# Transformer layer: feed-forward blocks, MLA and differential attention, layer norms

A Trainium2 kernel in Tile, and a series of changes to it. Each change is traced through the code, then its result is given.

Weights and the inputs of the projections are split into a rounded high part by `S.copy` and a remainder by `V.tensor_tensor`, and `triple` accumulates three matmuls for each product in PSUM banks of tag `mm`, in `Sliced` also of tag `tr`. `project` cuts a product into units of two k-tiles: `load` fills a `raw` tile, `prep` splits it into a ring pair, and the products for the two token halves follow, `b = 1` one unit behind once `lag[0]` is 1. `later` queues work on a heap ordered by step and then by queueing order; a step is one unit. `turn` transposes rows: `V.transpose` into a `blocks` tile, DMAs to DRAM, a DMA into a `turned` tile, and a copy or a `put` some steps later. Tracked tile accesses give the semaphores, and the slots of each tag (`act` 41, `tmp` 6, `mm` 5, `raw` 4) are handed out in the order of first writes in code.

## The inputs

The reference program's inputs, by name, type and shape:

~~~text
x: float32 [1, 256, 2048]
positions: int32 [1, 256]
ln1_g: float32 [1, 2048]
ln1_b: float32 [1, 2048]
ffn1_w_gate: float32 [1, 2048, 5632]
ffn1_w_up: float32 [1, 2048, 5632]
ffn1_w_down: float32 [1, 5632, 2048]
w_in: float32 [1, 2048, 8256]
mla_q_norm_g: float32 [1, 512]
mla_w_uq: float32 [1, 512, 1536]
mla_kv_norm_g: float32 [1, 512]
mla_w_uk: float32 [1, 512, 1024]
mla_w_uv: float32 [1, 512, 1024]
diff_lambda_q1: float32 [1, 128]
diff_lambda_k1: float32 [1, 128]
diff_lambda_q2: float32 [1, 128]
diff_lambda_k2: float32 [1, 128]
diff_subln_g: float32 [1, 256]
w_branch_mla: float32 [1, 1024, 2048]
w_branch_diff: float32 [1, 1024, 2048]
w_out: float32 [1, 2048, 2048]
ln2_g: float32 [1, 2048]
ln2_b: float32 [1, 2048]
ffn2_w_gate: float32 [1, 2048, 5632]
ffn2_w_up: float32 [1, 2048, 5632]
ffn2_w_down: float32 [1, 5632, 2048]
ln3_g: float32 [1, 2048]
ln3_b: float32 [1, 2048]
~~~

## The kernel

This version passes the check below. Parts that the changes do not touch are left out, as marked.

~~~python
import heapq
import math
from collections import deque
from contextlib import ExitStack, nullcontext
import concourse.bass as bass
import concourse.tile as tile
from concourse import mybir
from concourse.masks import make_identity
from concourse._compat import with_exitstack
F32 = mybir.dt.float32
F32R = mybir.dt.float32r
I32 = mybir.dt.int32
AF = mybir.ActivationFunctionType
ALU = mybir.AluOpType
AX = mybir.AxisListType
P = 128
T = 256
D = 2048
DFF = 5632
KD = D // P
KF = DFF // P
RANK = 512
ROPE = 64
HALF = ROPE // 2
MH = 8
DH = 4
DV = 256
G = 2
SLOTS = 41
LAG = 5
WARM = 12
ALPHA = 2.0 ** 0.25
LN_EPS = 1e-5
RMS_EPS = 1e-6
LAMBDA_INIT = 0.8 - 0.6 * math.exp(-0.0)
MLA_SCALE = 192 ** -0.5
DIFF_SCALE = 128 ** -0.5
SLOPES = [2.0 ** (-2.0 * (h + 1)) for h in range(DH)]
NEG = -3.0e38
MAGIC = 12582912.0
INV_2PI = 0.15915494309189535
HALF_PI = math.pi / 2.0
PI_LO = 3.1415925
# ... lines 44 to 52 left out
def layer_kernel(ctx: ExitStack, tc: tile.TileContext, a: dict, out: bass.AP):
    nc = tc.nc
    V, S, GP, PE = nc.vector, nc.scalar, nc.gpsimd, nc.tensor
    const = ctx.enter_context(tc.tile_pool(name="const", bufs=1))
    wpool = ctx.enter_context(tc.tile_pool(name="wpool", bufs=1))
    apool = ctx.enter_context(tc.tile_pool(name="apool", bufs=1))
    small = ctx.enter_context(tc.tile_pool(name="small", bufs=1))
    psum = ctx.enter_context(tc.tile_pool(name="psum", bufs=1, space=bass.MemoryType.PSUM))
    uid = [0]
    def nm(s):
        uid[0] += 1
        return f"{s}_{uid[0]}"
    def act_tile(shape, dt=F32, name="act"):
        return apool.tile(shape, dt, tag="act", name=nm(name), bufs=SLOTS)
    def tmp_tile(shape, name="tmp", dt=F32):
        return small.tile(shape, dt, tag="tmp", name=nm(name), bufs=6)
    def sm(n, name="sm", dt=F32):
        return small.tile([P, n], dt, tag="sm", name=nm(name), bufs=24)
    def mm_bank(name="mm"):
        return psum.tile([P, 512], F32, tag="mm", name=nm(name), bufs=5)
    def tr_bank(name="tr"):
        return psum.tile([P, 512], F32, tag="tr", name=nm(name), bufs=3)
    ident = const.tile([P, P], F32, name="ident")
    make_identity(nc, ident)
    warm = tr_bank()
    zero = const.tile([P, P], F32, name="zero")
    V.memset(zero, 0.0)
    for i in range(WARM):
        PE.matmul(warm[:, 0:P], zero, zero, start=True, stop=True)
    todo = []
    step = [0]
    def later(n, fn):
        uid[0] += 1
        heapq.heappush(todo, (step[0] + n, uid[0], fn))
    def tick():
        step[0] += 1
        while todo and todo[0][0] <= step[0]:
            heapq.heappop(todo)[2]()
    def flush():
        while todo:
            heapq.heappop(todo)[2]()
    class Acts:
        def __init__(self, k, name, kept=()):
# ... lines 96 to 101 left out
            self.raws = {}
        def raw(self, q, b):
            if q not in self.raws:
                self.raws[q] = act_tile([P, 2, 512], F32, self.name + "raw")
            return self.raws[q][:, b, :]
        def quad(self, q, b):
# ... lines 108 to 111 left out
            return hi[:, o:o + 4, :], lo[:, o:o + 4, :]
        def put(self, q, b, src, i0=0, n=4):
            hi, lo = self.quad(q, b)
            hi, lo = hi[:, i0:i0 + n, :], lo[:, i0:i0 + n, :]
            if len(src.shape) == 4:
                hi, lo = (v.rearrange("p k (i c) -> p k i c", i=4) for v in (hi, lo))
            self.made[q, b] = split(hi, lo, src)
            self.cast[q, b] = cast[0]
            self.ready.update((4 * q + i0 + i, b) for i in range(n))
        def at(self, which, k, b):
            assert (k, b) in self.ready, (self.name, k, b)
            return self.tiles[k // 8, b][which][:, k % 8, :]
    cast, lows, fetched, turned_out = [None], [None], [None], [None]
    def split(hi, lo, src):
        cast[0] = S.copy(hi, src)
        lows[0] = V.tensor_tensor(out=lo, in0=src, in1=hi.bitcast(F32), op=ALU.subtract)
        return lows[0]
# ... lines 129 to 132 left out
    def set_ring(n):
        while len(ring) > n:
            ring.pop(0)
        while len(ring) < n:
            ring.insert(0, [act_tile([P, 1024], F32R, "wring") for _ in range(2)])
    def catch_up(n):
        while len(behind) > n:
            behind.popleft()()
# ... lines 141 to 156 left out
    def look(n_loaded, n_prepared):
        ahead[:] = [n_loaded, n_prepared]
        advance(n_loaded, n_prepared)
    def unit(load, prep, now, later_on=None):
        if load is not None:
            load()
        loaded.append((prep, now, later_on))
        advance(*ahead)
    def next_pair():
        assert len(ring) > len(prepared) + lag[0], (len(ring), len(prepared), lag[0])
        catch_up(len(ring) - 1)
        pair = ring.pop(0)
        ring.append(pair)
        return pair
    def triple(o, xh, xl, wh, wl, first, last, again=False):
        PE.matmul(o, xh, wh, start=first, stop=False, skip_group_check=again)
        PE.matmul(o, xh, wl, start=False, stop=False, skip_group_check=again)
        PE.matmul(o, xl, wh, start=False, stop=last, skip_group_check=again)
    def project(w, x, k_tiles, width, done, k0=0, hook=None, between=None, norm=None, free=(3, 7)):
        banks = [None, None]
        units = k_tiles // G
        def products(b, j, pair):
            if j == 0:
                banks[b] = mm_bank()
            o = banks[b][:, :width]
            wh, wl = pair
            for g in range(G):
                k = j * G + g
                xk = k0 + k
                triple(o, x.at(0, xk, b), x.at(1, xk, b), wh[:, g, :], wl[:, g, :], k == 0, k == k_tiles - 1)
            if j == units - 1:
                done(b, banks[b])
        def one(j):
            st = {}
            parts = [slice(i * width, (i + 1) * width) for i in range(G)] if between is not None and j == 0 else [slice(0, G * width)]
            def load():
                st["raw"] = wpool.tile([P, G * width], F32, tag="raw", name=nm("raw"), bufs=4)
                for c in parts:
                    fetched[0] = nc.sync.dma_start(st["raw"][:, c], w[j][:, c])
            def prep():
                pair = [t[:, :G * width] for t in next_pair()]
                waits = ()
                if norm is not None and j >= free[0]:
                    if j >= free[1]:
                        waits = norm.applied[1], norm.root[1]
                    else:
                        waits = norm.x.made[0, 0], norm.root[0] if j == free[0] else norm.x.cast[0, 0]
                with ExitStack() as stack:
                    for i in waits:
                        stack.enter_context(tc.issue_after(i.ins))
                    for c in parts:
                        split(*(t[:, c] for t in pair), st["raw"][:, c])
                st["pair"] = [t.rearrange("p (g n) -> p g n", g=G) for t in pair]
            def second():
                if between is not None:
                    between(j)
                products(1, j, st["pair"])
            return load, prep, lambda: products(0, j, st["pair"]), second
        for j in range(units):
            if hook is not None:
                hook(j)
            unit(*one(j))
    FORMS = (1, 2, 3, 4, 5, 6, 7)
    class Seven:
        def __init__(self, raws, order=None, plain=None):
            self.raws, self.order, self.plain = raws, order, plain
            self.at_ = {}
            self.steps = [self.sums, lambda: self.pair(self.fa, 5, 6), lambda: self.pair(self.fb, 7, 3),
                          self.as_is, self.minus]
# ... lines 226 to 231 left out
        def sums(self):
# ... lines 233 to 235 left out
            for out, in0, in1 in ((self.fa[:, 0, :], a1, c1), (self.fb[:, 0, :], a1, a0),
                                  (self.fa[:, 1, :], a0, self.fa[:, 0, :]), (self.fb[:, 1, :], c0, self.fa[:, 1, :])):
                V.tensor_tensor(out=out, in0=in0, in1=in1, op=ALU.subtract)
        def pair(self, src, p0, p1):
            hi, lo = (act_tile([P, 2, 512], F32R, "xs") for _ in range(2))
            if self.order is None:
# ... lines 242 to 261 left out
        def __init__(self, x, q):
            self.at_ = {}
            self.x, self.q = x, q
# ... lines 265 to 284 left out
    line = []
    def behind_split(n):
        return tc.issue_after(line[-n].ins) if len(line) >= n else nullcontext()
    def split_in_line(strict, *a):
        with behind_split(1) if strict else nullcontext():
            line.append(split(*a))
    class Hybrid:
        def __init__(self, x, seven, k_tiles, small=False, extra=None, early=()):
            line.clear()
            self.x, self.seven, self.k_tiles, self.small, self.extra = x, seven, k_tiles, small, extra
# ... lines 295 to 305 left out
        def share(self):
            self.raws["21"] = self.raws["12"]
            self.shared = True
        def group(self, w0, w1, done, wide=False, seeded=False, gates=False):
# ... lines 310 to 312 left out
            R = self.raws
# ... lines 314 to 323 left out
            def bank(n):
                first = n not in banks
                if first:
                    banks[n] = mm_bank()
                return banks[n], first
            def begin():
                S.mul(bank("Y")[0], banks["X"], -1.0)
# ... lines 331 to 340 left out
            def seventh(p, s):
# ... lines 342 to 344 left out
                def load():
                    if s < 2 and load_block in there:
                        return
                    nc.sync.dma_start(R[load_block][s], source(load_block, s))
                def prep():
                    t = R[src][s]
                    last = None
                    if add is not None and (small or p != 7):
                        for i in {0: (0,), 1: tuple(range(1, end_s + 1)), 2: ()}[s]:
                            with nullcontext() if small else behind_split(s + 1):
                                last = V.tensor_tensor(out=R[src][i], in0=R[src][i], in1=R[add[1]][i], op=ALU.add)
                    if not small and p == 6:
                        nc.gpsimd.dma_start(R["12"][s], source("22", s), accum_op=ALU.add)
                    pair = [v[:, :tiles * 512] for v in next_pair()]
                    with tc.issue_after(last.ins) if last is not None and not small else nullcontext():
                        split_in_line(not small, *pair, t)
                    st["pair"] = [v.rearrange("p (g n) -> p g n", g=tiles) for v in pair]
                def now():
# ... lines 363 to 370 left out
                               s == end_s and g == tiles - 1 and p in stops, b in "XZ" or seeded)
                    if s == end_s and p in after:
                        after[p]()
                unit(load if load_block else None, prep, now)
            def plain(n, j, last=False):
                w = (w0, w1)[n]
                names = (("Y", "W"), ("Z", "X"))[n]
                st = {}
                def load():
                    st["raw"] = wpool.tile([P, 1024], F32, tag="raw", name=nm("raw"), bufs=4)
                    fetched[0] = nc.sync.dma_start(st["raw"], w[j])
                def prep():
                    pair = next_pair()
                    split_in_line(not small, *pair, st["raw"])
                    st["pair"] = [v.rearrange("p (g n) -> p g n", g=G) for v in pair]
                def now():
                    wh, wl = st["pair"]
                    for b in range(2):
                        o, first = bank(names[b])
                        for g in range(G):
                            k = 2 * j + g
                            triple(o, self.x.at(0, k, b), self.x.at(1, k, b), wh[:, g, :], wl[:, g, :],
                                   first and g == 0, last and g == 1, n == 1 or seeded)
                    if last:
                        with behind_split(1) if gates else nullcontext():
                            done(1, 0, banks["Z"], n2, ALU.add)
                            done(1, 1, banks["X"], q5, ALU.add)
                unit(load, prep, now)
# ... lines 399 to 414 left out
    class QuadForms:
        def __init__(self, spare):
            self.at_ = {}
            self.spare = spare
        def take(self, *forms):
# ... lines 420 to 427 left out
            return t[:, 0, :len(forms)], t[:, 1, :len(forms)]
        def steps(self, raw):
            def part(which, b):
                return turned(raw()[:, b, :])[:, 2 * which:2 * which + 2]
            def view(t):
                return t.rearrange("p (k i c) -> p k i c", k=2, i=4)
            def one():
                hi, lo = self.take(1)
                split(view(hi[:, 0]), view(lo[:, 0]), part(0, 0))
# ... lines 437 to 442 left out
            def first():
                split(*self.take(5, 6), self.fa)
            def second():
                split(*self.take(7, 3), self.fb)
            def as_is():
                hi, lo = self.take(2, 4)
                for b in range(2):
                    split(view(hi[:, b]), view(lo[:, b]), part(1, b))
            return [one, sums, first, second, as_is]
    class Sliced:
        def __init__(self, at):
            self.at = at
            self.R = {n: act_tile([P, 1024], F32, "sraw") for n in ("11", "12", "22")}
            self.reads = {n: 0 for n in self.R}
        def run(self, w0, w1, units, forms, fold, done, calls, tail=0):
            R = self.R
# ... lines 459 to 465 left out
            for u in units:
                if len(u) == 3:
                    key = plan[u[1]][3]
                    total[key] = total.get(key, 0) + 2
            def sums(key):
                bank = banks[key]
                if key == "A":
# ... lines 473 to 478 left out
                else:
# ... lines 480 to 483 left out
                    else:
                        fold(0, 1, n, -1.0)
                        fold(1, 1, n, 1.0)
            def add(key, xh, xl, wh, wl):
                if key not in banks:
                    banks[key] = tr_bank() if key in ("B", "C", "D") else mm_bank()
                    seen[key] = 0
                seen[key] += 1
                last = seen[key] == total[key]
                triple(banks[key], xh, xl, wh, wl, seen[key] == 1, last)
                if last:
                    if key in keys:
                        done(*key, banks[key])
                    else:
                        sums(key)
            held = {}
            def product(q, p):
                load_block, src, other, key = plan[p]
                st = {}
                def load():
                    w = (w0, w1)[load_block[1] == "2"]
                    j = 2 * q + (load_block[0] == "2")
                    if load_block == "21":
                        held["21"] = wpool.tile([P, 1024], F32, tag="raw", name=nm("raw"), bufs=4)
                        nc.sync.dma_start(held["21"], w[j])
                    else:
                        assert self.reads[load_block] == 0, (q, p, self.reads)
                        self.reads[load_block] = uses[load_block]
                        nc.sync.dma_start(R[load_block], w[j])
                def prep():
                    t = held["21"] if src == "21" else R[src]
                    if other is not None:
                        V.tensor_tensor(out=t, in0=t, in1=held["21"] if other == "21" else R[other], op=ALU.add)
                    for name in (src, other):
                        if name in R:
                            self.reads[name] -= 1
                    pair = next_pair()
                    split(*pair, t)
                    st["pair"] = [v.rearrange("p (g n) -> p g n", g=G) for v in pair]
                def now():
                    wh, wl = st["pair"]
                    xh, xl = forms[q].at_[p]
                    for g in range(G):
                        add(key, xh[:, g, :], xl[:, g, :], wh[:, g, :], wl[:, g, :])
                unit(load if load_block else None, prep, now)
            def plain(n, j, apart):
                st = {}
                def load():
                    st["raw"] = wpool.tile([P, 1024], F32, tag="raw", name=nm("raw"), bufs=4)
                    fetched[0] = nc.sync.dma_start(st["raw"], (w0, w1)[n][j])
                def prep():
                    pair = next_pair()
                    split(*pair, st["raw"])
                    st["pair"] = [v.rearrange("p (g n) -> p g n", g=G) for v in pair]
                def half(b):
                    wh, wl = st["pair"]
                    for g in range(G):
                        k = 2 * j + g
                        add((n, b), self.at(0, k, b), self.at(1, k, b), wh[:, g, :], wl[:, g, :])
                def both():
                    half(0)
                    half(1)
                if apart:
                    unit(load, prep, lambda: half(0), lambda: half(1))
                else:
                    unit(load, prep, both)
            for i, u in enumerate(units):
                for fn in calls.get(i, ()):
                    fn()
                if len(u) == 3:
                    product(*u[:2])
                else:
                    plain(*u, i >= len(units) - tail)
    def rows_to_quad(src, b, x, q, gain=None, shift=None, shared=False):
        t = tr_bank()
        for i in range(4):
# ... lines 560 to 575 left out
    def rstd(v, eps, n, between=None, root=None):
# ... lines 577 to 597 left out
        return f
    def turn_out(row, to):
        t = tmp_tile([P, 512], "blocks")
        V.transpose(t, row)
        for i in range(4):
            turned_out[0] = nc.gpsimd.dma_start(to.rearrange("(g r) (i f) -> i r g f", g=4, i=4)[i],
                                t[32 * i:32 * (i + 1), :].rearrange("r (g f) -> r g f", g=4))
    def turned(v):
        return v.rearrange("p (i k c) -> p k i c", i=4, k=4)
    def turn(row, use, wait, more, roomy=False):
        to = dram.tile([P, 512], F32, name=nm("turn"))
        turn_out(row, to)
        def back():
            t = act_tile([P, 512], F32, "turned") if roomy else tmp_tile([P, 512], "turned")
            nc.gpsimd.dma_start(t, to)
            later(more, lambda: use(turned(t)))
        later(wait, back)
    def turn_to_quad(row, b, x, q, wait, more):
        turn(row, lambda t: x.put(q, b, t), wait, more, True)
    def turn_to_cols(row, dst, b, wait, more):
        turn(row, lambda t: S.copy(dst[:, :, b * P:(b + 1) * P].rearrange("p k (i c) -> p k i c", i=4), t), wait, more)
    class LayerNorm:
        def __init__(self, scale, residual, g, bt, each, x=None, cols=None, at=((0, 2, 4, 6), (8, 11, 14, 17)), ahead=None, pending=None, due=(), past=None):
            self.scale = scale
            self.ahead = ahead
            self.x = x
            self.cols = None
            if cols is not None:
                t = tmp_tile([P, 2, KD], "cols")
                nc.gpsimd.dma_start(t.rearrange("p a k -> p (a k)"), cols)
                self.cols = [t[:, i, :] for i in range(2)]
            self.each = each
# ... lines 630 to 643 left out
            def gained(c):
                v = [tmp_tile([P, 512], "gp") for _ in range(2)]
                for t, src in zip(v, pending):
                    with tc.issue_after(fetched[0].ins):
                        nc.sync.dma_start(t, src[0:1, c * 512:(c + 1) * 512].partition_broadcast(P))
                def use(b):
                    z = self.z[b][c // 2][:, (c % 2) * 512:(c % 2) * 512 + 512]
                    with tc.issue_after((past() if past is not None and c == 0 else lows[0]).ins):
                        V.tensor_tensor(out=z, in0=z, in1=v[0], op=ALU.mult)
                    V.tensor_tensor(out=z, in0=z, in1=v[1], op=ALU.add)
                    S.mul(z, z, ALPHA)
# ... lines 655 to 658 left out
            def vector(i, h):
                t = self.gb[i][h] = act_tile([P, 1024], F32, "gb")
                nc.gpsimd.dma_start(t, (g, bt)[i][0:1, h * 1024:(h + 1) * 1024].partition_broadcast(P))
# ... lines 662 to 665 left out
            self.stats = [small.tile([P, 4, 6], F32, tag="bn", name=nm("bn"), bufs=4) for _ in range(2)]
        def fold(self, c, b, bank, sign):
            z = self.z[b][c // 2][:, (c % 2) * 512:(c % 2) * 512 + 512]
            V.scalar_tensor_tensor(out=z, in0=bank, scalar=sign * self.scale, in1=z, op0=ALU.mult, op1=ALU.add)
        def evac(self, c, b, bank):
            def root_table():
                with tc.issue_after(cast[0].ins):
                    S.activation(sm(1, "sq"), zero[:, 0:1], AF.Sqrt)
# ... lines 674 to 690 left out
            def count():
                V.bn_stats(self.stats[b][:, c, :], z)
                self.counted[b] += 1
# ... lines 694 to 701 left out
                def center(c):
                    V.scalar_tensor_tensor(out=zs[c], in0=zs[c], scalar=mv[:, 0:1], in1=gs[c],
                                           op0=ALU.subtract, op1=ALU.mult)
# ... lines 705 to 719 left out
    def ffn(n, x, wgu, wdn, residual, g, bt, each, first=None, between=None, nxt=None, cols=None, norm=None, pending=None):
        hb = {}
        hT = dram.tile([KF // 4, 2, P, 512], F32, name=f"hT{n}")
        def put_h(b, q):
            with behind_split(1):
                turn_out(hb[b, q], hT[q, b])
        def half(c, b, up, gate, wait=0):
            q = c // 2
            sg = tmp_tile([P, 256], "sg")
            S.activation(sg, gate, AF.Silu)
            if c % 2 == 0:
                hb[b, q] = tmp_tile([P, 512], "hb")
            o = (c % 2) * 256
            def product():
                with behind_split(3) if wait else nullcontext():
                    V.tensor_tensor(out=hb[b, q][:, o:o + 256], in0=up, in1=sg, op=ALU.mult)
            if wait:
                later(wait, product)
            else:
                product()
            if c % 2 == 1:
                later(12, lambda: put_h(b, q))
        def gu_done(c, b, bank):
            half(c, b, bank[:, 256:512], bank[:, 0:256])
        def sum_done(c, b, bank, snap, op):
            if snap is None:
                gu_done(c, b, bank)
                return
            t = tmp_tile([P, 512], "gus")
            V.tensor_tensor(out=t, in0=bank, in1=snap, op=op)
            half(c, b, t[:, 256:512], t[:, 0:256], 1)
        got, hq = {}, {}
        def get_h(q):
            raw = got[q] = act_tile([P, 2, 512], F32, "hraw")
            with tc.issue_after(turned_out[0].ins):
                for b in range(2):
                    nc.gpsimd.dma_start(raw[:, b, :], hT[q, b])
        def split_h(q):
            raw = got.pop(q)
            hq[q] = [act_tile([P, 2, 4, P], F32R, "h") for _ in range(2)]
            for b in range(2):
                split(*(t[:, b].rearrange("p k (i c) -> p k i c", i=4) for t in hq[q]), turned(raw[:, b, :]))
        def h_at(which, k, b):
            return hq[k // 4][which][:, b, k % 4, :]
        seven = Seven(x.raws)
        extra = Extra(x, 2)
# ... lines 766 to 805 left out
        def quad_units(quads):
            return [(m, 2 * q + i) for q in quads for m in range(2) for i in range(2)]
# ... lines 808 to 821 left out
            def call(i, fn):
                calls.setdefault(max(i, 0), []).append(fn)
# ... lines 824 to 843 left out
    def at_unit(u, fn):
        def hook(j):
            if j == u:
                fn()
        return hook
    def widen():
        set_ring(LAG + 5)
        lag[0] = LAG
    mask = const.tile([P, 384], F32, name="mask")
    bias = [const.tile([P, 384], F32, name=f"bias{h}") for h in range(DH)]
    sincos = const.tile([P, 2, 2, HALF], F32, name="sincos")
    lam = const.tile([P, 1], F32, name="lam")
    subg = const.tile([P, DV], F32, name="subg")
    def setup():
# ... lines 858 to 909 left out
        V.tensor_scalar(out=subg, in0=sg, scalar1=1.0 - LAMBDA_INIT, scalar2=None, op0=ALU.mult)
    def rope(dst1, dst2, src, b, heads):
        v = src.rearrange("p (h j i) -> p h j i", h=heads, j=2)
        n = heads * ROPE
        tc_ = tmp_tile([P, heads, 2, HALF], "ropec")
        ts_ = tmp_tile([P, heads, 2, HALF], "ropes")
        sin = sincos[:, b, 0, :].unsqueeze(1).unsqueeze(1).to_broadcast([P, heads, 2, HALF])
        cos = sincos[:, b, 1, :].unsqueeze(1).unsqueeze(1).to_broadcast([P, heads, 2, HALF])
        V.tensor_tensor(out=tc_, in0=v, in1=cos, op=ALU.mult)
        V.tensor_tensor(out=ts_, in0=v, in1=sin, op=ALU.mult)
        V.tensor_tensor(out=dst1, in0=tc_[:, :, 0, :], in1=ts_[:, :, 1, :], op=ALU.subtract)
        V.tensor_tensor(out=dst2, in0=ts_[:, :, 0, :], in1=tc_[:, :, 1, :], op=ALU.add)
    def to_cols(row, dst, b, n):
        t = tr_bank()
        for i in range(n):
            PE.transpose(t[:, i * P:(i + 1) * P], row[:, i * P:(i + 1) * P], ident)
        S.copy(dst[:, 0:n, b * P:(b + 1) * P], t[:, :n * P].rearrange("p (i t) -> p i t", i=n))
    def softmax(s, scale, bias_t):
        t = tmp_tile([P, 384], "st")
# ... lines 929 to 933 left out
        V.tensor_scalar(out=nmx, in0=mx, scalar1=-1.0, scalar2=None, op0=ALU.mult)
        p = small.tile([P, 384], F32, tag="p", name=nm("p"), bufs=3)
        sums = sm(2, "sums")
        S.activation(p[:, 0:P], t[:, 0:P], AF.Exp, bias=nmx[:, 0:1], accum_out=sums[:, 0:1])
        S.activation(p[:, P:384], t[:, P:384], AF.Exp, bias=nmx[:, 1:2], accum_out=sums[:, 1:2])
        r = sm(2, "rs")
        V.reciprocal(r, sums)
        return p, r
    SEG = ((0, P), (P, 384))
    def p_cols(p):
        t = tr_bank()
        for i in range(3):
            PE.transpose(t[:, i * P:(i + 1) * P], p[:, i * P:(i + 1) * P], ident)
        pt = small.tile([P, 384], F32, tag="p", name=nm("pt"), bufs=3)
        S.copy(pt, t[:, 0:384])
        return pt
    def turn_p(p, keep, more):
        t = tmp_tile([P, 384], "pblocks")
        V.transpose(t, p)
        to = dram.tile([P, 384], F32, name=nm("pturn"))
        nc.gpsimd.dma_start(to, t)
        def back():
            pt = small.tile([P, 384], F32, tag="p", name=nm("pt"), bufs=3)
            for k in range(4):
                nc.gpsimd.dma_start(pt[32 * k:32 * (k + 1), :].rearrange("f (b i c) -> f b i c", b=3, i=4),
                                    to.rearrange("(i f) (b k c) -> k f b i c", i=4, b=3, k=4)[k])
            keep["pt"] = pt
        later(more, back)
    def mixer(x):
        c_row = [act_tile([P, 1024], F32, "c_row") for _ in range(2)]
        kr_row = [tmp_tile([P, T], "kr_row") for _ in range(2)]
        gain = act_tile([P, 1024], F32, "gain")
        nc.gpsimd.dma_start(gain, a["c_gain"].partition_broadcast(P))
        cn = Acts(8, "cn")
        turns = {}
        seven = Seven(x.raws, None, x)
        for i, f in enumerate(seven.steps):
            later(14 + 2 * i, f)
        krT = act_tile([P, 2, T], F32, "krT")
        def c_norm(b, i):
# ... lines 974 to 982 left out
            turns[i, b] = dram.tile([P, 512], F32, name=nm("turn"))
            later(2, lambda: turn_out(c, turns[i, b]))
        def cq_done(b, bank):
            S.copy(c_row[b][:, 0:RANK], bank)
            c_norm(b, 0)
        def ckv1_done(b, bank):
            S.copy(c_row[b][:, 512:768], bank[:, 0:256])
        def ckv2_done(b, bank):
            S.copy(c_row[b][:, 768:1024], bank[:, 0:256])
            later(28 + 7 * b, lambda: c_norm(b, 1))
            kr = kr_row[b]
            V.memset(kr, 0.0)
            rope(kr[:, 0:32].unsqueeze(1), kr[:, 64:96].unsqueeze(1), bank[:, 256:320], b, 1)
            V.tensor_copy(kr[:, 160:256].rearrange("p (a c) -> p a c", a=3)[:, 0:3:2],
                          kr[:, 0:96].rearrange("p (a c) -> p a c", a=3)[:, 0:3:2])
            later(7, lambda: to_cols(kr, krT, b, 2))
        project(a["wc0"], x, KD, 512, cq_done)
        narrow_to(6)
        project(a["wc1"], x, KD, 256, ckv1_done)
        project(a["wc2"], x, KD, 320, ckv2_done)
        def cols_proj(w, xx, kt, name, k0=0, more=5):
            dst = act_tile([P, 4, T], F32, name)
            def done(b, bank):
                later(1, lambda: turn_to_cols(bank, dst, b, 4, more))
            project(w, xx, kt, 512, done, k0)
            return dst
        gate_rows = dram.tile([4, 2, 2, P, 512], F32, name="gates")
        def whole(t, bank, snap, op):
            if snap is None:
                S.copy(t, bank)
            else:
                V.tensor_tensor(out=t, in0=bank, in1=snap, op=op)
        def keep_gate(i, f, b, bank, snap=None, op=None):
            t = tmp_tile([P, 512], "gate")
            whole(t, bank, snap, op)
            nc.gpsimd.dma_start(gate_rows[f, i, b], t)
        look(3, 4)
        hy = Hybrid(x, seven, KD, True)
        for i, f in ((0, 0), (1, 0), (0, 2)):
            w = (a["wgm"], a["wgd"])[i]
            hy.group(w[f], w[f + 1], lambda n, b, bank, snap, op, i=i, f=f: keep_gate(i, f + n, b, bank, snap, op),
                     False, f == 2, True)
        def pair_cols(w, name):
            dst = [act_tile([P, 4, T], F32, name) for _ in range(2)]
            def done(n, b, bank, snap, op):
                t = tmp_tile([P, 512], name + "r")
                whole(t, bank, snap, op)
                later(1, lambda: turn_to_cols(t, dst[n], b, 4, 5))
            hy.group(w[0], w[1], done, False, True)
            return dst
        hy.share()
        dqT = pair_cols(a["wdq"], "dqT")
        dkT = pair_cols(a["wdk"], "dkT")
        dv = [act_tile([P, 1024], F32, "dv") for _ in range(2)]
        hy.group(a["wdv"][0], a["wdv"][1], lambda n, b, bank, snap, op: whole(
            dv[b][:, n * 512:(n + 1) * 512], bank, snap, op), False, True)
        look(0, 0)
        back = {}
        def c_back(j):
            if j == 0:
                pairs = [act_tile([P, 2, 512], F32, "turned") for _ in range(2)]
                for (i, b), src in turns.items():
                    back[i, b] = pairs[i][:, b, :]
                    nc.gpsimd.dma_start(back[i, b], src)
            if j >= 4:
                i, b = divmod(j - 4, 2)
                cn.put(i, b, turned(back[i, b]))
        def gate(i, f, hook=None):
            project((a["wgm"], a["wgd"])[i][f], x, KD, 512, lambda b, bank: keep_gate(i, f, b, bank), hook=hook)
        od = Acts(MH, "od")
        orows = {}
        def diff_head(h):
            st = {}
            def scores():
                pr = []
                for m in range(2):
                    s = tr_bank()
                    i = 2 * h + m
                    for b, (lo, hi) in enumerate(SEG):
                        PE.matmul(s[:, lo:hi], dqT[i // 4][:, i % 4, b * P:(b + 1) * P],
                                  dkT[i // 4][:, i % 4, 0:hi - lo], start=True, stop=True)
                    pr.append(softmax(s, DIFF_SCALE, bias[h]))
                (p1, r1), (p2, r2) = pr
# ... lines 1066 to 1072 left out
                st["p"] = p1
            def turn():
                turn_p(st["p"], st, 2)
            def values():
                pt = st["pt"]
                o = tr_bank()
                dvh = [t[:, h * DV:(h + 1) * DV] for t in dv]
                PE.matmul(o[:, 0:DV], pt[:, 0:P], dvh[0], start=True, stop=True)
                PE.matmul(o[:, DV:2 * DV], pt[:, P:T], dvh[0], start=True, stop=False)
                PE.matmul(o[:, DV:2 * DV], pt[:, T:384], dvh[1], start=False, stop=True)
                ss = sm(2, "oss")
                junk = tmp_tile([P, 512], "junk")
                for b in range(2):
                    S.activation(junk[:, b * DV:(b + 1) * DV], o[:, b * DV:(b + 1) * DV], AF.Square,
                                 accum_out=ss[:, b:b + 1])
                ms = sm(2, "oms")
                V.tensor_scalar(out=ms, in0=ss, scalar1=1.0 / DV, scalar2=None, op0=ALU.mult)
                r = rstd(ms, RMS_EPS, 2)
                if h % 2 == 0:
                    orows[h // 2] = act_tile([P, 2, 512], F32, "orow")
                orow = orows[h // 2][:, :, (h % 2) * DV:(h % 2) * DV + DV]
                for b in range(2):
                    V.scalar_tensor_tensor(out=orow[:, b, :], in0=o[:, b * DV:(b + 1) * DV],
                                           scalar=r[:, b:b + 1], in1=subg, op0=ALU.mult, op1=ALU.mult)
                if h % 2 == 1:
                    rows = orows.pop(h // 2)
                    for b in range(2):
                        later(2 + b, lambda b=b: turn_to_quad(rows[:, b, :], b, od, h // 2, 2, 3))
            return scores, turn, values
        for h in range(DH):
            for i, f in enumerate(diff_head(h)):
                later(1 + 5 * h + (0, 3, 8)[i], f)
        gate(1, 2, c_back)
        qT = [cols_proj(a["wuq"][c], cn, 4, "qT") for c in range(2)]
        qrT = act_tile([P, 4, T], F32, "qrT")
        def qr_done(b, bank):
            t = tmp_tile([P, 512], "qr")
            tv = t.rearrange("p (j h i) -> p j h i", j=2, h=MH)
            rope(tv[:, 0], tv[:, 1], bank, b, MH)
            later(1, lambda: turn_to_cols(t, qrT, b, 4, 5))
        project(a["wuq"][2], cn, 4, 512, qr_done)
        kT = [cols_proj(a["wuk"][c], cn, 4, "kT", 4, 5) for c in range(2)]
        v = [act_tile([P, 1024], F32, "v") for _ in range(2)]
        for c in range(2):
            project(a["wuv"][c], cn, 4, 512, lambda b, bank, c=c: S.copy(v[b][:, c * 512:(c + 1) * 512], bank), 4)
        om = Acts(MH, "om")
        def mla_head(h):
            st = {}
            def scores():
                s = tr_bank()
                for b, (lo, hi) in enumerate(SEG):
                    n = hi - lo
                    PE.matmul(s[:, lo:hi], qT[h // 4][:, h % 4, b * P:(b + 1) * P], kT[h // 4][:, h % 4, 0:n],
                              start=True, stop=False)
                    PE.matmul(s[:, lo:hi], qrT[:, h % 4, b * P:(b + 1) * P], krT[:, h // 4, 0:n],
                              start=False, stop=True)
                p, r = softmax(s, MLA_SCALE, mask)
                for b, (lo, hi) in enumerate(SEG):
                    V.tensor_scalar(out=p[:, lo:hi], in0=p[:, lo:hi], scalar1=r[:, b:b + 1], scalar2=None,
                                    op0=ALU.mult)
                st["p"] = p
            def turn():
                st["pt"] = p_cols(st["p"])
            def values():
                pt = st["pt"]
                o = tr_bank()
                PE.matmul(o[:, 0:T], v[0][:, h * P:(h + 1) * P], pt[:, 0:T], start=True, stop=False)
                PE.matmul(o[:, P:T], v[1][:, h * P:(h + 1) * P], pt[:, T:384], start=False, stop=True)
                for b in range(2):
                    om.put(h // 4, b, o[:, b * P:(b + 1) * P].unsqueeze(1), h % 4, 1)
            return scores, turn, values
        for h in range(MH):
            for i, f in enumerate(mla_head(h)):
                later(8 + 2 * h + 2 * i, f)
        gates = {}
        def get_gates(f):
            gates[f] = [act_tile([P, 2, 512], F32, "gate") for _ in range(2)]
            for i, t in enumerate(gates[f]):
                for b in range(2):
                    nc.gpsimd.dma_start(t[:, b, :], gate_rows[f, i, b])
        for f, at in enumerate((16, 20, 28, 32)):
            later(at, lambda f=f: get_gates(f))
        gate(1, 3)
        yq = Acts(KD, "y")
        diff_rows = {}
        def branch_diff(f):
            t = diff_rows[f] = act_tile([P, 2, 512], F32, "diff")
            project(a["wbd"][f], od, MH, 512, lambda b, bank: S.copy(t[:, b, :], bank))
        def branch_mla(f):
            g0, g1 = gates.pop(f)
# ... lines 1163 to 1165 left out
            def done(b, bank):
                V.tensor_tensor(out=y[:, b, :], in0=y[:, b, :], in1=g1[:, b, :], op=ALU.mult)
                V.tensor_tensor(out=g0[:, b, :], in0=bank, in1=g0[:, b, :], op=ALU.mult)
                V.tensor_tensor(out=y[:, b, :], in0=y[:, b, :], in1=g0[:, b, :], op=ALU.add)
                later(1, lambda: turn_to_quad(y[:, b, :], b, yq, f, *((4, 6) if f < 2 else (3, 3) if f == 2 else (1, 2))))
# ... lines 1171 to 1176 left out
    def narrow_to(n):
        lag[0] = 1
        catch_up(1)
        set_ring(n)
    dram = ctx.enter_context(tc.tile_pool(name="dram", bufs=1, space=bass.MemoryType.DRAM))
    res = [dram.tile([2, P, D], F32, name=f"res{i}") for i in range(2)]
    xq = Acts(KD, "x", (0, 1, 2))
    def load_x(q, b):
        raw = xq.raw(q, b) if q in xq.kept else tmp_tile([P, 512], "xraw")
        nc.sync.dma_start(raw, a["xT"][q, b])
        xq.put(q, b, raw.rearrange("p (k t) -> p k t", k=4))
    def first_tokens(j):
        if j % 2 == 0:
            load_x(j // 2, 0)
    def second_tokens(j):
        if j % 2 == 0:
            load_x(j // 2, 1)
    set_ring(LAG + 5)
    def keep(i):
        def each(b, c, z):
            nc.gpsimd.dma_start(res[i][b, :, c * 512:(c + 1) * 512], z)
        return each
# ... lines 1199 to 1212 left out
def _turned_rows(w):
    k, n = w.shape
    return w.reshape(k // 512, 4, 4, 32, n).transpose(0, 2, 1, 3, 4).reshape(k, n)
def _turned_cols(w):
    k, n = w.shape
    return w.reshape(k, n // 512, 4, 4, 32).transpose(0, 1, 3, 2, 4).reshape(k, n)
def _chunks(w, width):
    k, n = w.shape
    return w.reshape(k // (G * P), G, P, n // width, width).transpose(3, 0, 2, 1, 4).reshape(
        n // width, k // (G * P), P, G * width)
# ... lines 1223 to 1263 left out
def _build(arrays):
# ... lines 1265 to 1267 left out
    aps = {k: nc.dram_tensor(f"in_{k}_dram", v.shape, mybir.dt.from_np(v.dtype), kind="ExternalInput").ap()
           for k, v in arrays.items()}
    out = nc.dram_tensor("out_0_dram", (T, D), F32, kind="ExternalOutput").ap()
# ... lines 1271 to 1273 left out
def kernel(**inputs):
    from concourse.bass_utils import run_bass_kernel_spmd
    arrays = _layout(inputs)
    nc = _build(arrays)
    r = run_bass_kernel_spmd(nc, [{f"in_{k}_dram": v for k, v in arrays.items()}], core_ids=[0])
    return r.results[0]["out_0_dram"].reshape(1, T, D)
~~~

## The check

Each version is built for the chip and then run in the instruction-level simulator with its race detector on. The run must end, and the outputs must be finite and agree with the reference within bounds. A version can fail by a data race (a PSUM bank conflict among them), a semaphore race, a deadlock, NaN or inf, wrong values, a read of memory that it has not written, or a refusal by the build. The simulator fills memory that was never written with NaN and refuses most reads of bytes that still belong to an earlier tile. Tile gives a tile its slot at its first write; tiles of one tag take their slots in the order in which the code first writes them, while other ready work may be reordered; a deadlock over slots is found when the kernel is built.

## Change 1, to the kernel above

~~~diff
--- before.py
+++ after.py
@@ -608,12 +608,12 @@
         to = dram.tile([P, 512], F32, name=nm("turn"))
         turn_out(row, to)
         def back():
-            t = act_tile([P, 512], F32, "turned") if roomy else tmp_tile([P, 512], "turned")
+            t = tmp_tile([P, 512], "turned")
             nc.gpsimd.dma_start(t, to)
             later(more, lambda: use(turned(t)))
         later(wait, back)
     def turn_to_quad(row, b, x, q, wait, more):
-        turn(row, lambda t: x.put(q, b, t), wait, more, True)
+        turn(row, lambda t: x.put(q, b, t), wait, more)
     def turn_to_cols(row, dst, b, wait, more):
         turn(row, lambda t: S.copy(dst[:, :, b * P:(b + 1) * P].rearrange("p k (i c) -> p k i c", i=4), t), wait, more)
     class LayerNorm:
~~~

The change takes the `turned` tile in `back` from tag `tmp` for every caller of `turn`, including `turn_to_quad`, which used tag `act`. Two things are to be checked: whether the six `tmp` slots cover all tiles live while `turned` tiles for `od` and `yq` await `x.put`, and whether each slot's release precedes, on its engine's queue, the work that waits for that slot.

Count steps from the `diff_head` calls, one for each unit. `gate(1, 2, c_back)` takes steps 1 to 8 and `wuq[0]` steps 9 and 10. A row is turned in the unit that finishes it, loaded 4 steps later and copied 5 steps after that. So `turned` tiles load at 14 and 15 for `qT[0]`, 16 and 17 for `qT[1]`, and 18 for `qrT`. Head 1's `values` runs at 14, so the first `od` tile loads at 14 + 2 + 2 = 18. That is six of six slots, and the seventh first write is the `blocks` tile of `kT[1]`, also at 18.

The first copy, into `qT[0]`, stands at step 19 and is that tile's first write in tag `act`. Head 2's `values`, queued earlier for the same step, first writes `orows[1]` ahead of it. That row needs `ss`, which comes from the activations that write `junk`, a `tmp` tile behind `blocks`. `blocks` waits for a `turned` slot, the slot for the copy, the copy for the row, the row for `junk`, and `junk` for `blocks`.

Verdict: it deadlocks.

Result: the version deadlocked.

~~~text
DeadlockException: Deadlock detected!
Tile raw_1199_8731 (needed by I-8732, InstDMACopy from kernel.py::195) is waiting for a slot of tag 'raw' of pool 'wpool' (bufs=4); all of that tag's slots are held by raw_1179_8630, raw_1183_8654, raw_1186_8673, raw_1189_8691.
Tile mm_1122_8510 (needed by I-8511, InstMatmult from kernel.py::172) is waiting for a slot of tag 'mm' of pool 'psum' (bufs=5); all of that tag's slots are held by mm_1063_8329, mm_1075_8368, mm_1086_8392, mm_1111_8459, mm_1115_8473.
Tile blocks_1081_8380 (needed by I-8381, InstStreamTranspose from kernel.py::601) is waiting for a slot of tag 'tmp' of pool 'small' (bufs=6); all of that tag's slots are held by turned_1017_8205, turned_1029_8239, turned_1052_8303, turned_1065_8342, turned_1076_8375, turned_1078_8377.
[cut]
~~~

## Change 2, to the kernel above

This one passes the check and is taken as given; a later change starts from it.

~~~diff
--- before.py
+++ after.py
@@ -608,12 +608,12 @@
         to = dram.tile([P, 512], F32, name=nm("turn"))
         turn_out(row, to)
         def back():
-            t = act_tile([P, 512], F32, "turned") if roomy else tmp_tile([P, 512], "turned")
+            t = tmp_tile([P, 512], "turned")
             nc.gpsimd.dma_start(t, to)
             later(more, lambda: use(turned(t)))
         later(wait, back)
     def turn_to_quad(row, b, x, q, wait, more):
-        turn(row, lambda t: x.put(q, b, t), wait, more, True)
+        turn(row, lambda t: x.put(q, b, t), wait, more)
     def turn_to_cols(row, dst, b, wait, more):
         turn(row, lambda t: S.copy(dst[:, :, b * P:(b + 1) * P].rearrange("p k (i c) -> p k i c", i=4), t), wait, more)
     class LayerNorm:
@@ -731,8 +731,7 @@
                 hb[b, q] = tmp_tile([P, 512], "hb")
             o = (c % 2) * 256
             def product():
-                with behind_split(3) if wait else nullcontext():
-                    V.tensor_tensor(out=hb[b, q][:, o:o + 256], in0=up, in1=sg, op=ALU.mult)
+                V.tensor_tensor(out=hb[b, q][:, o:o + 256], in0=up, in1=sg, op=ALU.mult)
             if wait:
                 later(wait, product)
             else:
@@ -940,20 +939,13 @@
         V.reciprocal(r, sums)
         return p, r
     SEG = ((0, P), (P, 384))
-    def p_cols(p):
-        t = tr_bank()
-        for i in range(3):
-            PE.transpose(t[:, i * P:(i + 1) * P], p[:, i * P:(i + 1) * P], ident)
-        pt = small.tile([P, 384], F32, tag="p", name=nm("pt"), bufs=3)
-        S.copy(pt, t[:, 0:384])
-        return pt
-    def turn_p(p, keep, more):
+    def turn_p(p, keep, more, roomy=False):
         t = tmp_tile([P, 384], "pblocks")
         V.transpose(t, p)
         to = dram.tile([P, 384], F32, name=nm("pturn"))
         nc.gpsimd.dma_start(to, t)
         def back():
-            pt = small.tile([P, 384], F32, tag="p", name=nm("pt"), bufs=3)
+            pt = act_tile([P, 384], F32, "pt") if roomy else small.tile([P, 384], F32, tag="p", name=nm("pt"), bufs=3)
             for k in range(4):
                 nc.gpsimd.dma_start(pt[32 * k:32 * (k + 1), :].rearrange("f (b i c) -> f b i c", b=3, i=4),
                                     to.rearrange("(i f) (b k c) -> k f b i c", i=4, b=3, k=4)[k])
@@ -1003,7 +995,7 @@
         def cols_proj(w, xx, kt, name, k0=0, more=5):
             dst = act_tile([P, 4, T], F32, name)
             def done(b, bank):
-                later(1, lambda: turn_to_cols(bank, dst, b, 4, more))
+                later(1, lambda: turn_to_cols(bank, dst, b, 3, more))
             project(w, xx, kt, 512, done, k0)
             return dst
         gate_rows = dram.tile([4, 2, 2, P, 512], F32, name="gates")
@@ -1111,7 +1103,7 @@
             rope(tv[:, 0], tv[:, 1], bank, b, MH)
             later(1, lambda: turn_to_cols(t, qrT, b, 4, 5))
         project(a["wuq"][2], cn, 4, 512, qr_done)
-        kT = [cols_proj(a["wuk"][c], cn, 4, "kT", 4, 5) for c in range(2)]
+        kT = [cols_proj(a["wuk"][c], cn, 4, "kT", 4, 4) for c in range(2)]
         v = [act_tile([P, 1024], F32, "v") for _ in range(2)]
         for c in range(2):
             project(a["wuv"][c], cn, 4, 512, lambda b, bank, c=c: S.copy(v[b][:, c * 512:(c + 1) * 512], bank), 4)
@@ -1132,7 +1124,7 @@
                                     op0=ALU.mult)
                 st["p"] = p
             def turn():
-                st["pt"] = p_cols(st["p"])
+                turn_p(st["p"], st, 2, True)
             def values():
                 pt = st["pt"]
                 o = tr_bank()
@@ -1143,14 +1135,14 @@
             return scores, turn, values
         for h in range(MH):
             for i, f in enumerate(mla_head(h)):
-                later(8 + 2 * h + 2 * i, f)
+                later(3 + 2 * h + (0, 2, 6)[i], f)
         gates = {}
         def get_gates(f):
             gates[f] = [act_tile([P, 2, 512], F32, "gate") for _ in range(2)]
             for i, t in enumerate(gates[f]):
                 for b in range(2):
                     nc.gpsimd.dma_start(t[:, b, :], gate_rows[f, i, b])
-        for f, at in enumerate((16, 20, 28, 32)):
+        for f, at in enumerate((18, 20, 28, 32)):
             later(at, lambda f=f: get_gates(f))
         gate(1, 3)
         yq = Acts(KD, "y")
~~~

## Change 3, to the kernel above

~~~diff
--- before.py
+++ after.py
@@ -1027,7 +1027,7 @@
             def done(n, b, bank, snap, op):
                 t = tmp_tile([P, 512], name + "r")
                 whole(t, bank, snap, op)
-                later(1, lambda: turn_to_cols(t, dst[n], b, 4, 5))
+                later(1, lambda: turn_to_cols(t, dst[n], b, 4, 10))
             hy.group(w[0], w[1], done, False, True)
             return dst
         hy.share()
@@ -1040,10 +1040,9 @@
         back = {}
         def c_back(j):
             if j == 0:
-                pairs = [act_tile([P, 2, 512], F32, "turned") for _ in range(2)]
-                for (i, b), src in turns.items():
-                    back[i, b] = pairs[i][:, b, :]
-                    nc.gpsimd.dma_start(back[i, b], src)
+                for key, src in turns.items():
+                    back[key] = tmp_tile([P, 512], "turned")
+                    nc.gpsimd.dma_start(back[key], src)
             if j >= 4:
                 i, b = divmod(j - 4, 2)
                 cn.put(i, b, turned(back[i, b]))
@@ -1109,9 +1108,9 @@
             t = tmp_tile([P, 512], "qr")
             tv = t.rearrange("p (j h i) -> p j h i", j=2, h=MH)
             rope(tv[:, 0], tv[:, 1], bank, b, MH)
-            later(1, lambda: turn_to_cols(t, qrT, b, 4, 5))
+            later(1, lambda: turn_to_cols(t, qrT, b, 4, 10))
         project(a["wuq"][2], cn, 4, 512, qr_done)
-        kT = [cols_proj(a["wuk"][c], cn, 4, "kT", 4, 5) for c in range(2)]
+        kT = [cols_proj(a["wuk"][c], cn, 4, "kT", 4, 8) for c in range(2)]
         v = [act_tile([P, 1024], F32, "v") for _ in range(2)]
         for c in range(2):
             project(a["wuv"][c], cn, 4, 512, lambda b, bank, c=c: S.copy(v[b][:, c * 512:(c + 1) * 512], bank), 4)
~~~

The change lengthens the delay before `turned` tiles are copied into `dqT`, `dkT`, `qrT` and `kT`, and gives `c_back` four `tmp` tiles instead of two `act` pairs. Two things are to be checked: whether the copies into `kT` and `qrT` precede in code the `scores` that read them, and whether six `tmp` slots cover all `turned` tiles held together with the other `tmp` tiles.

Count steps from the `diff_head` calls, one for each unit; the `mla_head` calls come at step 22. `qrT` rows finish at 14 and 15, load at 18 and 19 and are copied at 28 and 29. `kT[0]` loads at 20 and 21 and is copied at 28 and 29, `kT[1]` at 30 and 31. `scores` of head 0 runs at 22 + 8 = 30, and head 4, the first on `kT[1]`, at 38, so every copy comes first.

`c_back` loads four tiles before unit 1, and `cn.put` frees them before units 5 to 8, each needing only its own load and the `cn` tiles in tag `act`. At step 18 four `qT` tiles, one `qrT` tile and one `blocks` make six; the `qT` copies then free slots one by one. At step 23 two `qrT` and four `kT` tiles fill all six, and head 3's `junk` at 24 waits. The copies into `qrT` and `kT[0]` were queued before `od`'s second `turned` pair, so in tag `act` nothing ahead of them depends on `junk`. They run and free four slots. In `pair_cols` copies follow the order of loads.

Verdict: it passes the check.

Result: the version passed the check.

## Change 4, on top of change 3

~~~diff
--- before.py
+++ after.py
@@ -1000,10 +1000,12 @@
         narrow_to(6)
         project(a["wc1"], x, KD, 256, ckv1_done)
         project(a["wc2"], x, KD, 320, ckv2_done)
-        def cols_proj(w, xx, kt, name, k0=0, more=5):
+        def cols_proj(w, xx, kt, name, k0=0, more=10):
             dst = act_tile([P, 4, T], F32, name)
             def done(b, bank):
-                later(1, lambda: turn_to_cols(bank, dst, b, 4, more))
+                t = tmp_tile([P, 512], name + "r")
+                S.copy(t, bank)
+                later(1, lambda: turn_to_cols(t, dst, b, 4, more))
             project(w, xx, kt, 512, done, k0)
             return dst
         gate_rows = dram.tile([4, 2, 2, P, 512], F32, name="gates")
~~~

The change copies each `cols_proj` bank into a `tmp` tile before `turn_to_cols` and raises the default `more` from 5 to 10. Two things are to be checked: whether six `tmp` slots cover these row tiles beside the `turned` tiles held for the longer delay, and whether the copies into `qT` precede in code the `scores` that read it.

Count steps from the `diff_head` calls, one for each unit. `wuq[0]` finishes at steps 10 and 11 and `wuq[1]` at 12 and 13, so their `turned` tiles load at 14 to 17, and with `more` at 10 the first copy stands at 24. In unit 18 `done` of `wuk[1]`, `b = 0`, writes its row tile, and step 18 loads the `qrT` tile. Six slots are then held, and the next first write is `blocks` for that `kT` row.

The row tile is freed only by `V.transpose`, which writes `blocks`. The `turned` tiles wait for `S.copy` into `qT[0]`, first written in tag `act` behind `orows[1]` of head 2's `values` at step 19. That row needs `ss` from the activations into `junk`, and `junk` follows `blocks` in tag `tmp`. So `blocks` waits for the copy, the copy for the row, the row for `junk`, and `junk` for `blocks`.

The second place holds: `qT`'s last copy is at 17 + 10 = 27, and `scores` of head 0 at 22 + 8 = 30. The circle at `blocks` stops the build.

Verdict: it deadlocks.

Result: the version deadlocked.

~~~text
DeadlockException: Deadlock detected!
Tile mm_1166_8542 (needed by I-8543, InstMatmult from kernel.py::172) is waiting for a slot of tag 'mm' of pool 'psum' (bufs=5); all of that tag's slots are held by mm_1084_8384, mm_1095_8408, mm_1121_8476, mm_1125_8489, mm_1132_8525.
Tile blocks_1090_8396 (needed by I-8397, InstStreamTranspose from kernel.py::601) is waiting for a slot of tag 'tmp' of pool 'small' (bufs=6); all of that tag's slots are held by kTr_1082_8382, turned_1023_8215, turned_1035_8249, turned_1059_8315, turned_1073_8356, turned_1085_8391.
Tile raw_1223_8816 (needed by I-8817, InstDMACopy from kernel.py::195) is waiting for a slot of tag 'raw' of pool 'wpool' (bufs=4); all of that tag's slots are held by raw_1196_8687, raw_1199_8707, raw_1209_8748, raw_1212_8771.
[cut]
~~~

## Change 5, on top of change 3

~~~diff
--- before.py
+++ after.py
@@ -65,7 +65,7 @@
     def act_tile(shape, dt=F32, name="act"):
         return apool.tile(shape, dt, tag="act", name=nm(name), bufs=SLOTS)
     def tmp_tile(shape, name="tmp", dt=F32):
-        return small.tile(shape, dt, tag="tmp", name=nm(name), bufs=6)
+        return small.tile(shape, dt, tag="tmp", name=nm(name), bufs=8)
     def sm(n, name="sm", dt=F32):
         return small.tile([P, n], dt, tag="sm", name=nm(name), bufs=24)
     def mm_bank(name="mm"):
@@ -190,7 +190,7 @@
             st = {}
             parts = [slice(i * width, (i + 1) * width) for i in range(G)] if between is not None and j == 0 else [slice(0, G * width)]
             def load():
-                st["raw"] = wpool.tile([P, G * width], F32, tag="raw", name=nm("raw"), bufs=4)
+                st["raw"] = wpool.tile([P, G * width], F32, tag="raw", name=nm("raw"), bufs=3)
                 for c in parts:
                     fetched[0] = nc.sync.dma_start(st["raw"][:, c], w[j][:, c])
             def prep():
@@ -377,7 +377,7 @@
                 names = (("Y", "W"), ("Z", "X"))[n]
                 st = {}
                 def load():
-                    st["raw"] = wpool.tile([P, 1024], F32, tag="raw", name=nm("raw"), bufs=4)
+                    st["raw"] = wpool.tile([P, 1024], F32, tag="raw", name=nm("raw"), bufs=3)
                     fetched[0] = nc.sync.dma_start(st["raw"], w[j])
                 def prep():
                     pair = next_pair()
@@ -504,7 +504,7 @@
                     w = (w0, w1)[load_block[1] == "2"]
                     j = 2 * q + (load_block[0] == "2")
                     if load_block == "21":
-                        held["21"] = wpool.tile([P, 1024], F32, tag="raw", name=nm("raw"), bufs=4)
+                        held["21"] = wpool.tile([P, 1024], F32, tag="raw", name=nm("raw"), bufs=3)
                         nc.sync.dma_start(held["21"], w[j])
                     else:
                         assert self.reads[load_block] == 0, (q, p, self.reads)
@@ -529,7 +529,7 @@
             def plain(n, j, apart):
                 st = {}
                 def load():
-                    st["raw"] = wpool.tile([P, 1024], F32, tag="raw", name=nm("raw"), bufs=4)
+                    st["raw"] = wpool.tile([P, 1024], F32, tag="raw", name=nm("raw"), bufs=3)
                     fetched[0] = nc.sync.dma_start(st["raw"], (w0, w1)[n][j])
                 def prep():
                     pair = next_pair()
@@ -604,16 +604,16 @@
                                 t[32 * i:32 * (i + 1), :].rearrange("r (g f) -> r g f", g=4))
     def turned(v):
         return v.rearrange("p (i k c) -> p k i c", i=4, k=4)
-    def turn(row, use, wait, more, roomy=False):
+    def turn(row, use, wait, more):
         to = dram.tile([P, 512], F32, name=nm("turn"))
         turn_out(row, to)
         def back():
-            t = act_tile([P, 512], F32, "turned") if roomy else tmp_tile([P, 512], "turned")
+            t = tmp_tile([P, 512], "turned")
             nc.gpsimd.dma_start(t, to)
             later(more, lambda: use(turned(t)))
         later(wait, back)
     def turn_to_quad(row, b, x, q, wait, more):
-        turn(row, lambda t: x.put(q, b, t), wait, more, True)
+        turn(row, lambda t: x.put(q, b, t), wait, more)
     def turn_to_cols(row, dst, b, wait, more):
         turn(row, lambda t: S.copy(dst[:, :, b * P:(b + 1) * P].rearrange("p k (i c) -> p k i c", i=4), t), wait, more)
     class LayerNorm:
@@ -1000,10 +1000,12 @@
         narrow_to(6)
         project(a["wc1"], x, KD, 256, ckv1_done)
         project(a["wc2"], x, KD, 320, ckv2_done)
-        def cols_proj(w, xx, kt, name, k0=0, more=5):
+        def cols_proj(w, xx, kt, name, k0=0, more=10):
             dst = act_tile([P, 4, T], F32, name)
             def done(b, bank):
-                later(1, lambda: turn_to_cols(bank, dst, b, 4, more))
+                t = tmp_tile([P, 512], name + "r")
+                S.copy(t, bank)
+                later(1, lambda: turn_to_cols(t, dst, b, 4, more))
             project(w, xx, kt, 512, done, k0)
             return dst
         gate_rows = dram.tile([4, 2, 2, P, 512], F32, name="gates")
~~~

The change raises tag `tmp` to eight slots, cuts tag `raw` to three, takes all of `turn`'s `turned` tiles from `tmp`, and copies `cols_proj` banks into `tmp` tiles with default `more` 10. Two things are to be checked: whether three `raw` slots cover the loads that `unit` issues before their `prep`, and whether eight `tmp` slots cover the row, `blocks` and `turned` tiles live together.

A `raw` tile lives from its `load` to the split in its `prep`; `look(3, 4)` lets three loaded units wait, so a fourth load waits for the oldest split. That split needs a ring pair freed by earlier products and no later `raw` tile. `held["21"]` lives over several products, yet the two slots beside it turn over by their own splits. Two more `tmp` tiles of 2 KiB equal the `raw` tile of 4 KiB given up.

Count steps from the `diff_head` calls, one for each unit. At 18 four `qT` tiles, the `kT` row, one `qrT` and one `od` tile make seven, and `blocks` is the eighth. At 19 the second `kT` row stands beside six `turned` tiles, and `junk` and then `pblocks` pass through the eighth slot before the next `qrT` load. The second `od` load is the ninth. It waits for the first `od` tile's `put`, which in tag `act` follows only `orows[1]` and `v`; `junk` had its slot, so it runs. The second `put` frees the slot for `blocks`, and after both puts the `qT` copies may run.

Verdict: it passes the check.

Result: the version passed the check.

## Change 6, on top of change 2

~~~diff
--- before.py
+++ after.py
@@ -608,12 +608,12 @@
         to = dram.tile([P, 512], F32, name=nm("turn"))
         turn_out(row, to)
         def back():
-            t = tmp_tile([P, 512], "turned")
+            t = act_tile([P, 512], F32, "turned") if roomy else tmp_tile([P, 512], "turned")
             nc.gpsimd.dma_start(t, to)
             later(more, lambda: use(turned(t)))
         later(wait, back)
     def turn_to_quad(row, b, x, q, wait, more):
-        turn(row, lambda t: x.put(q, b, t), wait, more)
+        turn(row, lambda t: x.put(q, b, t), wait, more, True)
     def turn_to_cols(row, dst, b, wait, more):
         turn(row, lambda t: S.copy(dst[:, :, b * P:(b + 1) * P].rearrange("p k (i c) -> p k i c", i=4), t), wait, more)
     class LayerNorm:
@@ -731,7 +731,8 @@
                 hb[b, q] = tmp_tile([P, 512], "hb")
             o = (c % 2) * 256
             def product():
-                V.tensor_tensor(out=hb[b, q][:, o:o + 256], in0=up, in1=sg, op=ALU.mult)
+                with behind_split(3) if wait else nullcontext():
+                    V.tensor_tensor(out=hb[b, q][:, o:o + 256], in0=up, in1=sg, op=ALU.mult)
             if wait:
                 later(wait, product)
             else:
~~~

The change returns `turn_to_quad`'s `turned` tiles to tag `act` and restores the `behind_split(3)` edge around the multiply in `product`. Two things are to be checked: whether the 41 `act` slots cover these `turned` tiles together with the `pt` tiles of `mla_head` and the gates, and whether the edge from `line[-3]` closes no cycle with the `tmp` slots that `product` writes and releases.

`narrow_to(6)` leaves six ring pairs, 12 `act` slots, and `tiles[k // 8, b][which]` gives `x` 8. Count steps from the `diff_head` calls, one for each unit. At 23 there are also `cn` 4, `od` 4, `qT` 2, `v` 2, `dv` 2, and one each for `krT`, `qrT`, `kT[0]` and the `orow`: 38. The first two `od` tiles, loaded at 18 and 19, were freed by `put` at 21 and 22. At 30 `cn`, `dv` and the `orow` are gone; with `kT[1]`, two `od` `turned` tiles and one `pt` the sum is 35, and the 4 tiles of `om` follow at 31, after the last products that read the 8 tiles of `x`. The first gates come at 40 and 42, after `gate(1, 3)` has read `x` for the last time.

`line[-3]` is a split that reads a weight tile and writes a ring pair; it touches no `tmp` tile. `assert len(ring) > len(prepared) + lag[0]` means that the pair's former products are in code before that `prep`, and two more preps follow before `product`. Everything the split waits for therefore precedes the multiply that frees `gus` and `sg`, and the edge closes no cycle.

Verdict: it passes the check.

Result: the version passed the check.

## Change 7, on top of change 5

~~~diff
--- before.py
+++ after.py
@@ -65,7 +65,7 @@
     def act_tile(shape, dt=F32, name="act"):
         return apool.tile(shape, dt, tag="act", name=nm(name), bufs=SLOTS)
     def tmp_tile(shape, name="tmp", dt=F32):
-        return small.tile(shape, dt, tag="tmp", name=nm(name), bufs=8)
+        return small.tile(shape, dt, tag="tmp", name=nm(name), bufs=6)
     def sm(n, name="sm", dt=F32):
         return small.tile([P, n], dt, tag="sm", name=nm(name), bufs=24)
     def mm_bank(name="mm"):
~~~

The change lowers the slot count of tag `tmp` from eight to six and leaves the rest as it was. Two things are to be checked: whether six slots cover the `cols_proj` row tiles and the `turned` tiles held until `turn_to_cols` and `turn_to_quad` use them, and whether the four `turned` tiles of `c_back` leave `diff_head` the `tmp` slots it needs.

Count steps from the `diff_head` calls, one for each unit. With `more` at 10, four `turned` tiles for `qT` load at 14 to 17, and their first copy stands at 24. In unit 18 `done` of `wuk[1]`, `b = 0`, writes a row tile, and step 18 loads the `qrT` tile: six of six slots. The next first write in tag `tmp` is the `turned` tile of `od`, due at 14 + 2 + 2 = 18 through `nc.gpsimd.dma_start(t, to)`.

The row tile is freed by `V.transpose` into its `blocks` tile, which comes after that `turned` tile in the tag. The `qT` tiles wait for the copy into `qT[0]`. In tag `act` that first write follows the tiles that `od.put` writes at step 21, and `od.put` reads the `turned` tile that has no slot. The `qrT` copy, at 28, comes later still. The `turned` tile of `od` thus waits for a copy that waits for that same tile.

`c_back`'s four tiles are freed by `cn.put` before units 5 to 8 and take no part. No slot is released, and the build stops.

Verdict: it deadlocks.

Result: the version deadlocked.

~~~text
DeadlockException: Deadlock detected!
Tile mm_1166_8542 (needed by I-8543, InstMatmult from kernel.py::172) is waiting for a slot of tag 'mm' of pool 'psum' (bufs=5); all of that tag's slots are held by mm_1084_8384, mm_1095_8408, mm_1121_8476, mm_1125_8489, mm_1132_8525.
Tile turned_1087_8393 (needed by I-8394, InstDMACopy from kernel.py::612) is waiting for a slot of tag 'tmp' of pool 'small' (bufs=6); all of that tag's slots are held by kTr_1082_8382, turned_1023_8215, turned_1035_8249, turned_1059_8315, turned_1073_8356, turned_1085_8391.
Tile raw_1212_8771 (needed by I-8772, InstDMACopy from kernel.py::195) is waiting for a slot of tag 'raw' of pool 'wpool' (bufs=3); all of that tag's slots are held by raw_1196_8687, raw_1199_8707, raw_1209_8748.
[cut]
~~~

## Change 8, to the kernel above

~~~diff
--- before.py
+++ after.py
@@ -1027,7 +1027,7 @@
             def done(n, b, bank, snap, op):
                 t = tmp_tile([P, 512], name + "r")
                 whole(t, bank, snap, op)
-                later(1, lambda: turn_to_cols(t, dst[n], b, 4, 5))
+                later(1, lambda: turn_to_cols(t, dst[n], b, 4, 10))
             hy.group(w[0], w[1], done, False, True)
             return dst
         hy.share()
@@ -1109,9 +1109,9 @@
             t = tmp_tile([P, 512], "qr")
             tv = t.rearrange("p (j h i) -> p j h i", j=2, h=MH)
             rope(tv[:, 0], tv[:, 1], bank, b, MH)
-            later(1, lambda: turn_to_cols(t, qrT, b, 4, 5))
+            later(1, lambda: turn_to_cols(t, qrT, b, 4, 10))
         project(a["wuq"][2], cn, 4, 512, qr_done)
-        kT = [cols_proj(a["wuk"][c], cn, 4, "kT", 4, 5) for c in range(2)]
+        kT = [cols_proj(a["wuk"][c], cn, 4, "kT", 4, 8) for c in range(2)]
         v = [act_tile([P, 1024], F32, "v") for _ in range(2)]
         for c in range(2):
             project(a["wuv"][c], cn, 4, 512, lambda b, bank, c=c: S.copy(v[b][:, c * 512:(c + 1) * 512], bank), 4)
~~~

The change lengthens the delay between loading a `turned` tile and copying it into `dqT`, `dkT` and `qrT` from 5 to 10 steps, and into `kT` from 5 to 8. Two things are to be checked: whether six `tmp` slots cover the `turned` tiles held that long beside the other `tmp` tiles, and whether the copies into `qrT` and `kT` precede in code the `scores` that read them.

Count steps from the `diff_head` calls, one for each unit. `qT` tiles load at 14 to 17 and are copied at 19 to 22. At 18 they, one `qrT` tile and one `blocks` make six, and head 2's `junk` at 19 reuses the `blocks` slot. At 23 two `qrT` and four `kT` tiles hold all six, and head 3's `junk` at 24 waits for a copy coded at 28. Tag `act` decides whether that copy may run early. `qrT` and `kT[0]` are first written at 28 by work queued at 18 and 20, ahead of the `od` `turned` tile queued at 26, the first `act` tile that depends on that `junk`. So these copies need only their own loads and earlier tiles, and four slots come free. In `pair_cols` copies follow the order of loads, so the oldest tile is released first.

`qrT` is copied at 28 and 29, `kT[0]` at 28 and 29, and `kT[1]` at 30 and 31. The `mla_head` calls come at step 22, so `scores` of head 0 runs at 30 and head 4, the first on `kT[1]`, at 38.

Verdict: it passes the check.

Result: the version passed the check.

## Change 9, on top of change 3

~~~diff
--- before.py
+++ after.py
@@ -1108,9 +1108,9 @@
             t = tmp_tile([P, 512], "qr")
             tv = t.rearrange("p (j h i) -> p j h i", j=2, h=MH)
             rope(tv[:, 0], tv[:, 1], bank, b, MH)
-            later(1, lambda: turn_to_cols(t, qrT, b, 4, 10))
+            later(1, lambda: turn_to_cols(t, qrT, b, 4, 5))
         project(a["wuq"][2], cn, 4, 512, qr_done)
-        kT = [cols_proj(a["wuk"][c], cn, 4, "kT", 4, 8) for c in range(2)]
+        kT = [cols_proj(a["wuk"][c], cn, 4, "kT", 4, 5) for c in range(2)]
         v = [act_tile([P, 1024], F32, "v") for _ in range(2)]
         for c in range(2):
             project(a["wuv"][c], cn, 4, 512, lambda b, bank, c=c: S.copy(v[b][:, c * 512:(c + 1) * 512], bank), 4)
~~~

The change sets the delay before the copies into `qrT` and `kT` back to 5 steps, leaving 10 for `dqT` and `dkT` and `c_back` on `tmp` tiles. Two things are to be checked: whether six `tmp` slots cover `c_back`'s four `turned` tiles beside the tiles of `diff_head`, and whether they cover the `turned` tiles that `pair_cols` holds for 10 steps beside its row and `blocks` tiles.

`c_back` loads four `turned` tiles when `j == 0`, before unit 1, and `cn.put` reads them at `j` 4 to 7. Head 0's `scores`, one step later, calls `softmax` twice, each with one `st` tile that its two Exp calls free: four and two make six. `turn` at step 4 adds one `pblocks` tile, freed by its DMA. A `put` needs only its own load and the `cn` tiles, first written in tag `act` before units 5 and 6. `orows[0]`, the first row computed through `junk`, comes at step 9. No release of the four depends on a later `tmp` tile.

In `pair_cols` each `done` writes one row `t`, freed by `V.transpose` into `blocks`; `blocks` is freed by the DMAs of `turn_out`, and `turned` by `S.copy` into `dst[n]` 10 steps after its load. A group makes four `turned` tiles, all loaded after its last rows are transposed but the first two at most. Should the six slots be full, a further `blocks` waits for the oldest copy. That copy needs its own load and the slot of `dst[n]`; copies keep the order of loads, so it waits for no later row, and the tag drains.

Verdict: it passes the check.

Result: the version passed the check.
